# A change to a kernel

A Trainium2 kernel in Tile. Each change is traced through the code before it is run; then its result is given, and at the end why.

## The inputs

From the reference program:

~~~python
D_MODEL = 1024
BATCH = 1
SEQ = 512
DEPTH = 2
N_MIXERS = 4
HEAD_DIM = 64
ROPE_THETA = 500000.0
ROT_DIM = HEAD_DIM // 4
Q_BLOCK = 128
A_HEADS = 16
A_KV_HEADS = 4
A_WINDOW = 128
B_HEADS = 16
B_Q_RANK = 384
B_KV_RANK = 256
B_NOPE = 64
B_ROPE = 32
B_V = 64
C_HEADS = 16
C_KV_HEADS = 4
C_CMP_LEN = 32
C_CMP_STRIDE = 16
C_CMP_HIDDEN = 128
C_SEL_LEN = 64
C_N_SEL = 16
C_WINDOW = 512
D_HEADS = 8
D_SUB = 64
M_GROUPS = 4
M_PER_GROUP = 8
M_EXPERTS = M_GROUPS * M_PER_GROUP
M_TOPK = 2
M_HIDDEN = 512
LN_EPS = 1e-5
RMS_EPS = 1e-6
D_MIX = D_MODEL
N_GROUPS = 4
GROUP_WIDTH = D_MIX // N_GROUPS
N_HEADS_GROUP = GROUP_WIDTH // HEAD_DIM
CONF_KERNEL = 31
SHORT_KERNEL = 3
FFN_KERNEL = 3
D_FF = 2816
BLOCK_Q = 128
RET_CHUNK = 128
ROPE_BASE = 10000.0
NORM_EPS = 1e-6
N_IN_SLICES = 12
D_IN = N_IN_SLICES * GROUP_WIDTH
_drawn_inputs = setup_inputs
def setup_inputs(seed=0):
    out = dict(first_inputs(seed))
    for name, value in second_inputs(seed + 1).items():
        if name != "x":
            out[name + "_2"] = value
    return out
def setup_inputs(seed=0):
    import zlib
    import numpy as np
    out = dict(_drawn_inputs(seed))
    spreads = {}
    factors = {'b_q_norm': 7.01, 'b_kv_norm': 3.987, 'conf_dw_b_2': 2.848, 'conf_ln_b_2': 5.999}
    for name, (base, spread) in spreads.items():
        noise = np.random.default_rng([zlib.crc32(name.encode()), seed]).standard_normal(out[name].shape)
        drawn = base * np.exp(spread * noise) if base else spread * noise
        out[name] = jnp.asarray(drawn.astype(out[name].dtype))
    for name, factor in factors.items():
        out[name] = (out[name] * factor).astype(out[name].dtype)
    return out
~~~

## The kernel

This version passes the check below. Parts that the changes do not touch are left out, as marked.

~~~python
import math
from contextlib import ExitStack
import numpy as np
import concourse.bass as bass
import concourse.tile as tile
from concourse import mybir
from concourse.bass import ds
F32 = mybir.dt.float32
F32R = mybir.dt.float32r
BF16 = mybir.dt.bfloat16
I32 = mybir.dt.int32
U32 = mybir.dt.uint32
# ... lines 13 to 16 left out
T = 512
D = 1024
NT = 4
BIG = 1.0e30
LOW = -3.0e38
ALPHA = (2 * 2) ** 0.25
LN_EPS = 1e-5
RMS_EPS = 1e-6
NE = 32
CAP = 64
NB = 36
NWT = 17
OVERFLOW = True
FF = 2816
FP = 14
PREP = {"a": (1, 0, 5, 8), "b": (1, 0, 3, 8), "mix": (2, 1, 5, 12), "mixout": (1, 0, 4, 14), "ffn": (1, 1, 8, 8), "ffnout": (2, 0, 6, 12)}
FL = 2
AS = 4
SB_PLAN = (0, 0, ("s", 6), (2, 0), 0, 1, (2, 2), 1, (3, 3), 1, (1, 2), 0, (2, 3), 0, (1, 3), 1, (2, 3), 1, (4, 3))
def host_constants():
    c = {}
    f = np.float32
    pos = np.arange(T, dtype=f)
    def rope_table(inv):
        ang = (pos[:, None] * inv[None, :].astype(f)).astype(f).astype(np.float64)
# ... lines 42 to 61 left out
    c["t_iota"] = np.broadcast_to(np.arange(1, CAP + 1, dtype=f), (128, CAP)).copy()
    c["t_desc"] = np.broadcast_to(np.arange(8, 0, -1, dtype=f), (128, 8)).copy()
# ... lines 64 to 70 left out
    for h in range(4):
        lg = math.log1p(-2.0 ** (-5.0 - h))
        dec.append(np.where(x >= 0, np.exp(np.maximum(x, 0) * lg) * 0.125, 0.0))
    c["t_decay"] = np.stack(dec).astype(f)
    return c
class XT:
    def __init__(self, b, n):
        self.tiles = []
        self.grow(b, n)
    def grow(self, b, n):
        for i in range(0, n, 2):
            if n - i >= 2:
                self.tiles.append((b.bt([128, 2, T], F32R, "xh"), b.bt([128, 2, T], F32R, "xl")))
            else:
                t = b.bt([128, 2, T], F32R, "xhl")
                self.tiles.append((t[:, 0:1], t[:, 1:2]))
    def pair(self, k):
        return self.tiles[k // 2]
    def __getitem__(self, k):
        h, l = self.tiles[k // 2]
        return h[:, k % 2], l[:, k % 2]
class Build:
    def __init__(self, tc, I, out, ctx):
        self.tc, self.nc, self.I, self.out = tc, tc.nc, I, out
        nc = self.nc
        pool = lambda n, **k: ctx.enter_context(tc.tile_pool(name=n, bufs=1, **k))
        self.cst = pool("cst")
        self.bigp = pool("bigp")
        self.wtp = pool("wtp")
        self.smp = pool("smp")
# ... lines 101 to 107 stand in the diff
        self.mhalf = self.cst.tile([128, 1], F32, name="mhalf")
        self.junk = self.cst.tile([128, 512], BF16, name="junk")
        nc.vector.memset(self.mhalf, -0.5)
        self.tq, self.pre_q, self.deferred = [], iter(()), []
        self.bg = iter(())
# ... lines 113 to 123 left out
    def nm(self, p):
        self.n += 1
        return f"{p}{self.n}"
    def bt(self, shape, dt=F32, name="b"):
        self.live += 1
        assert self.live <= NB, "big slots"
        return self.bigp.tile(shape, dt, name=self.nm(name), tag="big", bufs=NB)
    def free(self, n=1):
        self.live -= n
        assert self.live >= 0
        self.pump()
    def wt(self, shape, dt=F32, name="w"):
        return self.wtp.tile(shape, dt, name=self.nm(name), tag="wt", bufs=NWT)
    def sm(self, cols, name="s"):
        if cols <= 16:
            return self.smp.tile([128, cols], F32, name=self.nm(name), tag="sm", bufs=32)
        return self.smp.tile([128, cols], F32, name=self.nm(name), tag="sml", bufs=5)
    def ps(self, shape, name="p", dt=F32):
        return self.psp.tile(shape, dt, name=self.nm(name), tag="ps", bufs=8)
    def push(self, specs, cap):
        self.queue.extend((sp, cap) for sp in specs)
        self.pump()
    def recap(self, cap):
        self.queue = [(sp, cap) for sp, _ in self.queue]
        self.pump()
    def pump(self):
# ... lines 150 to 156 stand in the diff
            self.stream += cost
            st = self.bigp.tile(shape, F32, name=self.nm("st"), tag="big", bufs=NB)
            for dst, src in parts:
                self.nc.sync.dma_start(dst(st), src)
            self.ready.append([st, split, cost, 0])
    def split(self, e, eng=None):
        nc = self.nc
        assert self.live < NB, "big slots"
        st, _, _, _ = e
        shape = list(st.shape)
        hi = self.bigp.tile(shape, F32R, name=self.nm("hi"), tag="big", bufs=NB)
        lo = self.bigp.tile(shape, F32R, name=self.nm("lo"), tag="big", bufs=NB)
# ... lines 169 to 171 left out
    def part(self, name):
        self.prep_as = PREP[name]
        self.recap(self.prep_as[3])
    def prep(self, n=None, age=None, look=None):
        d = self.prep_as
        n, age, look = (d[i] if x is None else x for i, x in enumerate((n, age, look)))
        for e in self.ready[:look]:
            if n and e[1] and e[3] >= age:
                self.split(e)
                n -= 1
            e[3] += 1
    def take(self):
        assert self.ready, (self.live, self.stream)
        if self.ready[0][1]:
            self.split(self.ready[0], self.nc.vector)
        t, _, cost, _ = self.ready.pop(0)
        self.taken.append(cost)
        return t
    def done(self):
        n = sum(self.taken)
        self.taken = []
        self.stream -= n
        self.free(n)
# ... lines 195 to 205 left out
    def tm_block(self, xT, order, consume, n=512, lag=None, late=False, hooks={}):
# ... lines 207 to 210 left out
        for t in range(NT):
            s = slice(t * 128, (t + 1) * 128)
# ... lines 213 to 215 left out
            for i, k in enumerate(order):
# ... lines 217 to 231 left out
    def tm_block_k(self, xT, order, consume, n=512, pre=None):
        pp = [self.ps([128, 512])[:, :n] for _ in range(NT)]
        for i, k in enumerate(order):
            if i % 2 == 0:
                hi, lo = self.take()
            for t in range(NT):
                if pre and i == 0:
                    pre(t)
                s = slice(t * 128, (t + 1) * 128)
# ... lines 241 to 257 left out
    def split_to(self, *parts):
        for hi, _, src in parts:
            self.nc.scalar.activation(hi, src, AF.Copy)
        for hi, lo, src in parts:
            self.nc.vector.tensor_tensor(out=lo, in0=src, in1=hi.bitcast(F32), op=ALU.subtract)
# ... lines 263 to 269 left out
    def brow(self, *vs):
        t = self.bt([128, D], F32, "gb")
# ... lines 272 to 279 left out
    def ln_chunk(self, c, gb, between=None, st=None):
# ... lines 281 to 292 left out
        for s in (slice(0, 512), slice(512, 1024)):
            nc.vector.scalar_tensor_tensor(h[:, s], h[:, s], r, gb[1][:, s], op0=ALU.mult, op1=ALU.add)
    def rstd2(self, ss, eps):
# ... lines 296 to 298 left out
        nc.gpsimd.tensor_scalar(r, r, 1.0 / D, eps, op0=ALU.mult, op1=ALU.add)
        nc.gpsimd.tensor_tensor(r, r, self.mhalf, op=ALU.pow)
        return r
    def ln_parts(self, c, gb, su):
        nc = self.nc
        h = [self.h[c][:, q * 512:(q + 1) * 512] for q in range(2)]
        nm, v = self.sm(1), self.sm(2)
        nc.vector.tensor_scalar(nm, su[:, 0:1], su[:, 1:2], -1.0 / D, op0=ALU.add, op1=ALU.mult)
        for q in range(2):
            nc.scalar.activation(self.junk, h[q], AF.Square, bias=nm, accum_out=v[:, q:q + 1])
# ... lines 309 to 311 left out
        for q in range(2):
            nc.vector.scalar_tensor_tensor(x[q], h[q], nm, gb[0][:, q * 512:(q + 1) * 512], op0=ALU.add, op1=ALU.mult)
# ... lines 314 to 317 left out
    def t_chunk(self, srcs, c):
        nc = self.nc
        if self.xT is None:
            self.xT = XT(self, 8)
        xT = self.xT
        s = slice(c * 128, (c + 1) * 128)
        for j in range(2):
# ... lines 325 to 327 left out
            self.split_to(*((*(x[:, :, s] for x in xT.pair(4 * j + k)), p[:, k:k + 2]) for k in (0, 2)))
    def later(self, c, fn):
        self.tq.append((c, fn))
# ... lines 331 to 349 left out
        for _ in range(n):
# ... lines 351 to 353 left out
        for _ in range(n):
# ... lines 355 to 366 left out
    def specs_a(self):
# ... lines 368 to 371 left out
        for half in range(2):
            for gp in range(2):
                v = wo[gp * 512:(gp + 1) * 512, half * 512:(half + 1) * 512].rearrange("(q f d) c -> q d f c", q=2, f=4)
                for f in (0, 2):
                    o.append(([((lambda t, q=q: t[q * 64:(q + 1) * 64]), v[q][:, f:f + 2]) for q in range(2)], [128, 2, 512], True))
        return s, o
    def layer_a(self):
        nc, I = self.nc, self.I
# ... lines 380 to 383 left out
        self.push(s[:1], 20)
        for c in range(1, NT):
            nc.sync.dma_start(self.h[c], x[c * 128:(c + 1) * 128])
        self.push(s[1:4], 20)
# ... lines 388 to 390 left out
        self.push(s[4:], 16)
# ... lines 392 to 395 left out
        self.push(o, 12)
        xT = self.xT = XT(self, 8)
        kv = [self.bt([128, 2, 512], F32, "kv") for _ in range(2)]
        qq = [[self.bt([128, 2, 512], F32, "q") for _ in range(2)] for _ in range(2)]
        def eat(dst, nh):
            def f(t, p):
                d = dst[t // 2][:, t % 2]
                nc.scalar.copy(d, p)
# ... lines 404 to 409 left out
        self.split(self.ready[0], nc.vector)
# ... lines 411 to 413 left out
        for _ in self.tm_block_k(xT, k8, eat(kv, 4), pre=lambda t: arrive(t) if t >= AS else None):
# ... lines 415 to 418 left out
        kd = [self.bt([128, 2, 4, 2, 64], F32, "kd") for _ in range(2)]
# ... lines 420 to 423 left out
        kTs = [self.bt([128, 2, T], F32, "kT") for _ in range(2)]
        kT = [kTs[g // 2][:, g % 2] for g in range(4)]
        qT = []
        def tr_q(q):
            qTs = [self.bt([128, 2, T], F32, "qT") for _ in range(2)]
            qT.extend(qTs[j // 2][:, j % 2] for j in range(4))
            for j in range(4):
# ... lines 431 to 433 left out
                (nc.vector.tensor_copy if j % 2 else nc.scalar.copy)(qT[4 * q + j], p)
        def tr_k(g):
# ... lines 436 to 438 left out
            (nc.vector.tensor_copy if g % 2 else nc.scalar.copy)(kT[g], p)
# ... lines 440 to 443 left out
        for _ in q0:
            pass
        q1 = self.tm_block(xT, k8, eat(qq[1], 8))
        next(q1)
        tr_q(0)
        self.free(2)
        oT = XT(self, 4)
        scale = 0.125
        P, PT, st, out, gb = {}, {}, {}, {}, []
        def width(u):
            return 256 if u % 4 else 128
        def S_(u, mid=None):
# ... lines 456 to 459 left out
            bs = slice(b * 128, (b + 1) * 128)
            mx, nm, es, sums = self.sm(8), self.sm(8), self.sm(8), self.sm(8)
            hs = slice(8 * q, 8 * q + 8)
            P[u] = {}
            for g in range(2):
                pe = [self.ps([128, 2, 256]) for _ in range(2)]
                for m in range(2):
                    for i in range(2):
                        r = slice(i * 64, (i + 1) * 64)
                        nc.tensor.matmul(pe[i][:, m, :wd], qT[4 * q + 2 * g + m][r, bs], kT[2 * q + g][r, kb0:kb0 + wd], start=True, stop=True)
# ... lines 470 to 478 left out
            nc.vector.scalar_tensor_tensor(nm, mx, scale, sink[:, hs], op0=ALU.mult, op1=ALU.max)
            nc.vector.tensor_tensor(out=es, in0=sink[:, hs], in1=nm, op=ALU.subtract)
            nc.vector.tensor_scalar(nm, nm, -1.0, None, op0=ALU.mult)
            st[u] = nm, es, sums
        def E_(u, i):
            nm, es, sums = st[u]
            for h in range(4 * i, 4 * i + 4):
                x = P[u][h]
                nc.scalar.activation(x, x, AF.Exp, bias=nm[:, h:h + 1], scale=scale, accum_out=sums[:, h:h + 1])
            if i:
                nc.scalar.activation(es, es, AF.Exp)
        def N_(u):
            nm, es, sums = st.pop(u)
# ... lines 492 to 501 left out
        def PT_(u):
            PT[u] = []
            nkb = width(u) // 128
            for gi in range(2):
                for kb in range(nkb):
                    pt = self.ps([128, 4, 128])
                    for hh in range(4):
                        nc.tensor.transpose(pt[:, hh], P[u][4 * gi + hh][:, kb * 128:(kb + 1) * 128], self.ident)
                    y = self.wt([128, 4, 128], F32, "PT")
                    (nc.vector.tensor_copy if kb else nc.scalar.copy)(y, pt)
                    PT[u].append(y)
            del P[u]
        def PV_(u):
            q, b = u // 4, u % 4
            nkb = width(u) // 128
            po = self.ps([128, 4, 128])
            for kb in range(nkb):
                tb = b + 1 - nkb + kb
                for gi in range(2):
                    g = 2 * q + gi
                    nc.tensor.matmul(po[gi * 64:(gi + 1) * 64], kv[tb // 2][:, tb % 2, 256 + g * 64:320 + g * 64], PT[u][gi * nkb + kb],
                                     start=(kb == 0), stop=(kb == nkb - 1))
            del PT[u]
            out[u] = po
        def O_(u):
            q, b = u // 4, u % 4
            po = out.pop(u)
            bs = slice(b * 128, (b + 1) * 128)
            self.split_to(*((*(x[:, :, bs] for x in oT.pair(4 * q + k)), po[:, k:k + 2]) for k in (0, 2)))
        S_(0)
        E_(0, 0)
        E_(0, 1)
        next(q1)
        N_(0)
        S_(1)
        E_(1, 0)
        def attend():
            for u in range(8):
                if u == 2:
                    tr_q(1)
                    oT.grow(self, 4)
                    gb.extend([self.brow(I["ln_g"][0, 0]), self.brow(I["ln_b"][0, 0])])
                PT_(u)
                if u < 7:
                    E_(u + 1, 1)
                if u < 6:
                    S_(u + 2, lambda: N_(u + 1))
# ... lines 549 to 554 left out
                if u == 1:
                    for _ in q1:
                        pass
                    self.free(8)
                    self.part("a")
                yield
                PV_(u)
                if u < 6:
                    E_(u + 2, 0)
            O_(7)
            yield
        self.proj_ln(oT, gb, attend(), {6: 1, 7: 1}, 12)
        self.free(8)
    def proj_ln(self, oT, gb, side, at, nfree):
        nc = self.nc
        st = [self.sm(12) for _ in range(NT)]
        def eat(half):
            def f(t, p):
                hc = self.h[t][:, half * 512:(half + 1) * 512]
                nc.vector.scalar_tensor_tensor(hc, hc, ALPHA, p, op0=ALU.mult, op1=ALU.add)
                if half:
                    self.ln_chunk(t, gb, st=st[t])
                    self.after(t)
                else:
                    self.ln_half(t, 0, st[t])
            return f
        k8 = list(range(8))
        main = self.tm_block_k(oT, k8, eat(0))
        for i, _ in enumerate(side):
            for _ in range(at.get(i, 0)):
                next(main)
        for _ in main:
            pass
        self.free(nfree)
        self.recap(NB)
        for _ in self.tm_block(oT, k8, eat(1), hooks=self.hooks):
            pass
        self.free(2)
    def specs_moe(self, l):
        g, u, d = self.I["moe_w_gate"][l], self.I["moe_w_up"][l], self.I["moe_w_down"][l]
        s = []
        for p in range(NE // 2):
            for w in (g, u):
                for k in (0, 2, 4, 6):
                    for e in (2 * p, 2 * p + 1):
                        s.append(([(lambda t: t, w[e].rearrange("(p k) c -> p k c", k=8)[:, k:k + 2])], [128, 2, 512], False))
            for k in range(4):
                for e in (2 * p, 2 * p + 1):
                    s.append(([(lambda t: t, d[e].rearrange("(p k) c -> p k c", k=4)[:, k:k + 1])], [128, 1, 1024], False))
# ... lines 604 to 611 stand in the diff
        nc.sync.dma_start(self.wr[:, :, 4:36], I["moe_w_expert"][l].rearrange("(k p) c -> p k c", p=128))
        t = lambda n, *sh: self.rt.tile([128, NT, *sh], F32, name=self.nm(n), tag=n)
        self.rg = {n: t(n, w) for n, w in (("gl", 4), ("gy", 4), ("es", 8), ("m8", 8), ("ee", 16), ("top", 2), ("sel", 32), ("R", 32))}
        self.R = self.rg["R"]
        self.st0 = {"P": self.wt([128, NT, 2 * CAP], F32R, "P"), "px": [self.ps([128, 64, 8]) for _ in range(2)]}
        self.xr, self.pl = {}, {}
    def moe_x(self, c):
        nc = self.nc
        xs = self.xr[c] = []
        for j in range(2):
# ... lines 622 to 626 left out
            nc.scalar.copy(x, p)
            xs.append(x)
    def moe_logits(self, c):
# ... lines 630 to 636 left out
        nc.scalar.copy(lt, p)
# ... lines 638 to 640 left out
    def moe_route(self, c):
# ... lines 642 to 657 left out
        nc.scalar.copy(g["gl"][:, c], pl[:, 0:4])
# ... lines 659 to 662 left out
        ix = self.rt.tile([128, 8], U32, name=self.nm("ix"), tag="ix", bufs=4)
# ... lines 664 to 676 left out
    def moe_rank(self, c):
# ... lines 678 to 686 left out
        nc.vector.scalar_tensor_tensor(self.R[:, c:c + 2], pr, 1.0, sel[:, c:c + 2], op0=ALU.add, op1=ALU.mult)
        yield
        sh = [128, 2, 2, CAP]
        nc.vector.tensor_tensor(out=self.st0["P"][:, c:c + 2].rearrange("p c (e j) -> p c e j", e=2),
                                in0=self.R[:, c:c + 2, 0:2, None].to_broadcast(sh),
                                in1=self.iota[:, None, None, :].to_broadcast(sh), op=ALU.is_equal)
# ... lines 693 to 698 stand in the diff
        n = int(np.prod(shape[1:]))
        t = self.rt.tile([128, n], F32, name=self.nm("r"), tag="rs" if n <= 32 else "rb", bufs=5 if n <= 32 else 1)
        if len(shape) == 3:
            return t.rearrange("p (a b) -> p a b", a=shape[1])
        return t.rearrange("p (a b c) -> p a b c", a=shape[1], b=shape[2])
    def moe_weights(self):
# ... lines 705 to 730 left out
        Wt = self.rt.tile([128, NT, 32, 3], BF16, name=self.nm("Wt"), tag="Wt")
        for i in range(3):
            nc.vector.tensor_copy(Wt[:, :, :, i], w)
            if i < 2:
                nc.vector.tensor_tensor(out=w, in0=w, in1=Wt[:, :, :, i], op=ALU.subtract)
        self.Wt = Wt
    def moe_onehot(self, st):
        nc = self.nc
        P = st["P"] = self.wt([128, NT, 2 * CAP], F32R, "P")
        sh = [128, NT, 2, CAP]
        nc.vector.tensor_tensor(out=P.rearrange("p c (e j) -> p c e j", e=2), in0=st["R"][:, :, :, None].to_broadcast(sh),
# ... lines 742 to 746 left out
    def moe_pick(self, st, c, j):
        for n, src in enumerate((self.hh, self.hl)):
            self.nc.tensor.matmul(st["px"][j], st["P"][:, c], src[c][:, j * 512:(j + 1) * 512],
# ... lines 750 to 756 stand in the diff
            (nc.vector.tensor_copy if j else nc.scalar.copy)(o, i)
    def moe_gather(self, st):
# ... lines 759 to 764 left out
    def moe_back(self, st):
# ... lines 766 to 768 left out
        for c in range(NT):
            nc.tensor.matmul(pw, P16[:, c], st["W"][:, c], start=(c == 0), stop=(c == NT - 1))
        ws = self.sm(1)
        for e in range(2):
            r = slice(e * 64, (e + 1) * 64)
# ... lines 774 to 777 left out
        C = self.wt([128, NT, 128], F32R, "C")
        nc.scalar.copy(C, pc)
# ... lines 780 to 793 stand in the diff
        for k in range(0, 8, 2):
            we = [take(), take()]
            for kk in (k, k + 1):
                for e in range(2):
                    r = slice(e * 64, (e + 1) * 64)
                    nc.tensor.matmul(p[r], st["xT"][kk // 4][:, kk % 4, r], we[e][:, kk - k], start=(kk == 0), stop=(kk == 7))
# ... lines 800 to 810 left out
    def moe_hT(self, st):
# ... lines 812 to 816 left out
        nc.scalar.copy(st["hT"], p)
    def moe_down(self, st, take):
        nc = self.nc
        pd = [self.ps([128, 512]) for _ in range(2)]
        for k in range(4):
            we = [take(), take()]
            for j in range(2):
                for e in range(2):
                    r = slice(e * 64, (e + 1) * 64)
# ... lines 826 to 828 left out
        for j in range(2):
# ... lines 830 to 832 left out
            st["y"].append((yh, yl))
    def moe_combine(self, st, first, last=None):
# ... lines 835 to 850 left out
    def moe_start(self):
        nc, st = self.nc, self.st0
# ... lines 853 to 867 left out
        for c, (parts, shape, _) in enumerate(self.hs):
# ... lines 869 to 895 left out
    def moe_main(self, l, before, last):
        nc = self.nc
        np_ = NE // 2
        self.moe_start()
        sts = [{"R": self.R[:, :, 2 * p:2 * p + 2], "W": self.Wt[:, :, 2 * p:2 * p + 2]} for p in range(np_)]
        sts[0].update(self.st0)
        for p, st in enumerate(sts):
            if p == 2:
# ... lines 904 to 910 stand in the diff
            else:
                self.free(8)
                before()
            self.moe_gate(st, self.take)
            if p == 0:
                self.moe_back(st)
                self.moe_most()
            if p and p != 2:
                self.moe_combine(sts[p - 1], p == 1)
            self.moe_up(st, self.take)
            if nx:
                self.moe_gather(nx)
            self.moe_hT(st)
            if nx:
                self.moe_xT(nx)
            if p == 1:
                self.recap(24)
            self.moe_down(st, self.take)
            if p == 0:
                for c in range(NT):
                    nc.gpsimd.tensor_tensor(out=self.h[c], in0=self.hh[c].bitcast(F32), in1=self.hl[c].bitcast(F32), op=ALU.add)
        self.moe_combine(sts[-1], False, last)
    def moe_most(self):
        nc = self.nc
        m = self.sm(1)
        nc.vector.tensor_reduce(m, self.R.rearrange("p c e -> p (c e)"), axis=AX, op=ALU.max)
        p = self.ps([128, 128])
        nc.tensor.transpose(p[:1], m, self.ident)
        self.most = self.rt.tile([1, 1], I32, name=self.nm("mi"), tag="mi")
        nc.vector.tensor_reduce(self.most, p[:1], axis=AX, op=ALU.max)
    def moe_overflow(self, l):
        nc, tc, I = self.nc, self.tc, self.I
        x = self.bigp.tile([128, 1024], F32, name=self.nm("Rx"), tag="big", bufs=NB)
        R = x[:, 0:128].rearrange("p (c e) -> p c e", c=NT)
        Wt, wx = (x[:, i:i + 192].bitcast(BF16).rearrange("p (c e k) -> p c e k", c=NT, k=3) for i in (128, 320))
        most = nc.values_load(self.most[0:1, 0:1], min_val=0, max_val=T)
        with tc.If(most > CAP):
            nc.vector.tensor_copy(R, self.R)
            nc.vector.tensor_copy(Wt, self.Wt)
            with tc.For_i(0, (T - 1) // CAP, 1):
                nc.vector.tensor_scalar(R, R, float(-CAP), None, op0=ALU.add)
                with tc.For_i(0, NE // 2, 1) as p:
                    def dyn():
# ... lines 954 to 958 left out
                        v = I["moe_w_down"][l].rearrange("(a two) (p k) c -> a two p k c", two=2, k=4)
                        for k in range(4):
# ... lines 961 to 974 stand in the diff
                    self.moe_gate(st, take)
                    self.moe_up(st, take)
# ... lines 977 to 980 left out
                    nc.vector.tensor_copy(tmp[:, :, 0:30], R[:, :, 2:32])
                    nc.vector.tensor_copy(tmp[:, :, 30:32], R[:, :, 0:2])
                    nc.vector.tensor_copy(R, tmp)
                    nc.vector.tensor_copy(wx[:, :, 0:30], Wt[:, :, 2:32])
                    nc.vector.tensor_copy(wx[:, :, 30:32], Wt[:, :, 0:2])
                    nc.vector.tensor_copy(Wt, wx)
    def specs_b(self):
        I = self.I
# ... lines 989 to 991 left out
        for i in range(4):
# ... lines 993 to 996 left out
            g.append((parts, [128, 2, 2, 4, 64], True))
        o = self.spec_tm(I["b_w_o"][0], 0) + self.spec_tm(I["b_w_o"][0], 512)
        return a, g, o
    def start_b(self):
        nc, I = self.nc, self.I
# ... lines 1002 to 1005 left out
        cq, ckv = XT(self, 3), XT(self, 2)
# ... lines 1007 to 1013 left out
        def down(t):
            self.flush(t)
            s = slice(t * 128, (t + 1) * 128)
# ... lines 1017 to 1021 left out
            for b in (1, 0) if t else (0, 1):
# ... lines 1023 to 1027 left out
                if b:
                    nc.scalar.copy(c1[:, :128], pp[1][:, :128])
# ... lines 1030 to 1043 left out
            def rest():
# ... lines 1045 to 1050 left out
                self.split_to(*((*(y[:, :, s] for y in x.pair(k)), src)
# ... lines 1052 to 1054 left out
        for t in range(NT):
            rest.append(down(t))
# ... lines 1057 to 1061 left out
        self.free(8)
        self.b0 = rt, cq, ckv, pkr, rest[3]
    def layer_b(self):
        nc, I = self.nc, self.I
        for _ in self.down:
# ... lines 1067 to 1072 left out
        ring = [self.bt([128, 2, T], F32, "kr") for _ in range(2)]
        def q_step(g, t, ws):
            if t == 0:
                Q[g] = [self.bt([128, 2, 2, 192], F32, "q") for _ in range(2)]
                ws += [self.take(), self.take()]
            s = slice(t * 128, (t + 1) * 128)
# ... lines 1079 to 1086 left out
            nc.scalar.copy(d.rearrange("p j (x d) -> p j x d", d=64)[:, :, 0:3:2],
# ... lines 1088 to 1097 left out
        def k_step(u, ws):
            if u % 2 == 0:
                ws.append(self.take())
# ... lines 1101 to 1108 left out
        def v_step(g, t, ws):
            hi, lo = ws[0]
            if t == 0:
                V[g] = self.bt([128, NT, 4, 64], F32, "v")
            s = slice(t * 128, (t + 1) * 128)
# ... lines 1114 to 1120 left out
            (nc.scalar.copy if t % 2 else nc.vector.tensor_copy)(V[g][:, t].rearrange("p h d -> p (h d)"), p)
# ... lines 1122 to 1133 left out
        def fill():
            for g in range(4):
                yield from group(g)
            self.free(5)
# ... lines 1138 to 1140 left out
        def T_(u):
            qT[u] = []
            for i in range(2):
# ... lines 1144 to 1149 left out
                qT[u].append(x[:m])
            if u % 2:
                del Q[u // 2]
                self.free(2)
        def blocks(big, small, i):
            return [big[:, 896:1024], small[:, 256 * i:256 * i + 256], big[:, 512:896], big[:, 0:512]]
        def S_(u):
# ... lines 1157 to 1160 left out
            for i in range(2):
                big = self.bt([128, D], F32, "P")
                p2, p3 = self.ps([128, 512]), self.ps([128, 512])
                src = [p2[:, 384:512], p1[:, 256 * i:256 * i + 256], p2[:, 0:384], p3]
                dst = blocks(big, small, i)
# ... lines 1166 to 1175 left out
                P[u].append(dst)
# ... lines 1177 to 1191 left out
                        nc.vector.tensor_scalar(x, x, r, None, op0=ALU.mult)
        def PT_(u):
            PT[u] = self.transpose_causal(P.pop(u))
            self.free(2)
        def PV_(u):
            po = self.causal_pv(PT.pop(u), lambda kb, i: V[u // 2][:, kb, 2 * (u % 2) + i])
            self.split_to((*oT[u], po))
            if u % 2:
                del V[u // 2]
                self.free(1)
        next(fl), next(fl)
        rest3()
        for i in range(2):
            nc.scalar.copy(ring[1][:64, i], pkr[:64])
            nc.vector.tensor_copy(ring[0][64:96, i], pkr[64:96])
        for _ in range(8):
            next(fl)
        self.free(1)
        T_(0)
        st = S_(0)
        E_(0, *st)
        T_(1)
        for _ in range(4):
            next(fl)
        N_(0, st[1])
        oT = XT(self, 0)
        def attend():
            for u in range(8):
                if u % 2 == 0:
                    oT.grow(self, 2)
                if u < 7:
                    st = S_(u + 1)
                PT_(u)
                if u < 7:
                    E_(u + 1, *st)
                for i in range(5):
# ... lines 1228 to 1232 left out
                yield
                PV_(u)
            self.free(2)
            yield
        gb = [self.brow(I["ln_g"][1, 0]), self.brow(I["ln_b"][1, 0])]
        self.proj_ln(oT, gb, attend(), {6: 2, 7: 1}, 0)
        self.free(8)
    def load_mix_params(self, l):
        I = self.I
        raw = self.wt([128, 256], F32, "raw")
        n = 0
        for name in ("conf_dw_w", "conf_dw_b", "conf_ln_g", "conf_ln_b", "ret_norm_g", "sc_conv_w"):
            v = I[name + "_2"][l]
# ... lines 1246 to 1253 left out
    def columns(self, n, blocks, tag):
# ... lines 1255 to 1259 left out
        t = self.rt.tile([128, blocks, n], F32, name=self.nm("cp"), tag=tag)
# ... lines 1261 to 1273 left out
    def pre_start(self, c):
# ... lines 1275 to 1280 left out
        def parts():
# ... lines 1282 to 1285 left out
            if c == NT - 1:
                self.free(1)
# ... lines 1288 to 1290 left out
        for _ in range(n):
# ... lines 1292 to 1298 left out
    def post_norm(self, g, src, c, ss, sg):
# ... lines 1300 to 1303 left out
        nc.vector.tensor_scalar(ss[:, 2:3], ss[:, 0:1], ss[:, 1:2], 1.0 / D, op0=ALU.add, op1=ALU.mult)
        r = self.rstd(ss[:, 2:3], RMS_EPS)
        self.pre_finish(1)
        for s, y in ((slice(0, 512), sg), (slice(512, 1024), x)):
# ... lines 1308 to 1310 left out
    def fm_split(self, n, consume):
        ws = [self.take() for _ in range(n)]
        pp = [self.ps([128, T]) for _ in range(n)]
        for s in (slice(0, 256), slice(256, 512)):
            self.flush(1 if s.start == 0 else 3)
            xT = self.xT
            for i, ((hi, lo), p) in enumerate(zip(ws, pp)):
# ... lines 1318 to 1335 left out
    def mix(self, l):
        nc, I = self.nc, self.I
# ... lines 1338 to 1344 left out
        mT = XT(self, 0)
        mT.tiles = [None] * 4
        def put(k, hi_src, lo_eng=None):
            if mT.tiles[k // 2] is None:
                mT.tiles[k // 2] = (self.bt([128, 2, T], F32R, "mh"), self.bt([128, 2, T], F32R, "ml"))
# ... lines 1350 to 1353 left out
        def eat_c(i, p):
            if i < 2:
                x = self.wt([128, T], F32, "ci")
                nc.scalar.activation(x, p, AF.Tanh, scale=0.5)
                cin.append(x)
# ... lines 1359 to 1361 left out
        def taps():
            for m in range(2):
                a, x = self.wt([128, T], F32, "acc"), cin[m]
                acc.append(a)
# ... lines 1366 to 1372 left out
        xT = self.xT
        self.bg = taps()
        sqk = [self.bt([128, 2, T], F32, "sqk") for _ in range(2)]
        vs = self.bt([128, NT, 256], F32, "vs")
        rqt = [self.bt([128, NT, 256], F32, "rqt")]
        def sb(j):
# ... lines 1379 to 1382 left out
            for b in (3, 2, 0, 1):
                for i in range(2):
                    r = slice(i * 64, (i + 1) * 64)
                    nc.tensor.matmul(src[i][b], qT[r, b * 128:(b + 1) * 128], kT[r, :(b + 1) * 128], start=True, stop=True)
            part = lambda big, small, i: [big[:, 896:1024], small[:, i], big[:, 512:896], big[:, 0:512]]
            z, u, m = [], [], []
            for i in range(2):
                zb.append(self.bt([128, D], F32, "z"))
                z.append(part(zb[i], zs, i))
# ... lines 1392 to 1397 left out
            ub = [self.bt([128, D], F32, "u") for _ in range(2)]
# ... lines 1399 to 1436 left out
        S = [sb(0), sb(1)]
# ... lines 1438 to 1477 left out
        def ret(j):
# ... lines 1479 to 1486 left out
            S = []
            for i in range(2):
                big = self.bt([128, D], F32, "S")
# ... lines 1490 to 1494 left out
            po = self.causal_pv(S, lambda kb, i: vr[:, kb, (2 * j + i) * 64:(2 * j + i + 1) * 64])
# ... lines 1496 to 1575 left out
        R = [ret(0), ret(1)]
# ... lines 1577 to 1579 left out
        next(R[0])
        self.free(2)
        self.fm(xT, sc_c)
        next(R[0])
        self.fm(xT, sc_h)
        next(R[0])
        next(R[1])
        self.fm(xT, sc_h)
        next(R[0])
        next(R[1])
        self.fm(xT, r_g)
        next(R[1])
# ... lines 1592 to 1594 left out
        next(R[1])
# ... lines 1596 to 1603 left out
        self.free(8 + 3)
# ... lines 1605 to 1607 left out
        self.free(8)
    def out_norm(self, xT, order, g, parts=None):
# ... lines 1610 to 1619 left out
        def eat0(t, p):
            sss.append(self.sm(3))
            sg.append(self.post_half(gpost, add(0, t, p), t, sss[t]))
        def eat1(t, p):
# ... lines 1624 to 1629 left out
            if self.pre is not None:
                self.deferred.append(go)
        for _ in self.tm_block_k(xT, order, eat0):
            pass
        if parts is not None:
            self.free(2)
        for _ in self.tm_block(xT, order, eat1, lag=3, late=True):
            pass
        self.free(1 if parts is None else 3)
    def transpose_causal(self, P):
# ... lines 1640 to 1642 left out
        for i in range(2):
            for kbs in ((0,), (1, 3), (2,)):
# ... lines 1645 to 1657 left out
                (nc.scalar.copy if (kbs[0] + i) % 2 else nc.vector.tensor_copy)(x[:, :o], p[:, :o])
        return PT
    def causal_pv(self, PT, v):
        po = self.ps([128, T])
        for kb in range(NT):
            for i in range(2):
                self.nc.tensor.matmul(po[i * 64:(i + 1) * 64, kb * 128:], v(kb, i), PT[i][kb], start=(kb == 0), stop=(kb == NT - 1))
        return po
    def specs_ffn(self, l):
        I = self.I
# ... lines 1668 to 1673 left out
    def ffn(self, l):
        nc, I = self.nc, self.I
# ... lines 1676 to 1678 left out
        def eat(m):
            def g(p):
# ... lines 1681 to 1684 left out
                cc.append(y)
# ... lines 1686 to 1691 left out
                t = self.bt([128, 2, T], F32R, "a")
                aT[m - 22] = t[:, 0], t[:, 1]
                self.split_to((t[:, 0], t[:, 1], a))
# ... lines 1695 to 1700 left out
        f = [[self.bt([128, 2, 512], F32, "f") for _ in range(2)] for _ in range(2)]
        def put(half):
            def g(t, p):
                nc.scalar.copy(f[half][t // 2][:, t % 2], p)
# ... lines 1705 to 1708 left out
        self.free(FP)
# ... lines 1710 to 1712 left out
        self.free(8)
# ... lines 1714 to 1717 left out
        self.free(22 - FP)
    def run(self):
        nc, I = self.nc, self.I
        def to_moe(l):
# ... lines 1722 to 1731 stand in the diff
        def to_next(c):
            if c == 0:
                self.xT = None
            self.pre_start(c)
        for l in range(2):
# ... lines 1737 to 1741 left out
            def before():
                if l == 0:
                    a, g, o = self.specs_b()
                    self.xT = XT(self, 8)
                    self.down = self.start_b()
                    self.push(a, 12)
                    self.push(g, 16)
                    self.push(o, 8)
                else:
                    a, b, o = self.specs_mix(0)
                    self.push(a, 10)
                    self.push(b + o, 8)
# ... lines 1754 to 1757 left out
            def last(c, su):
# ... lines 1759 to 1809 left out
                if c == NT - 1:
                    self.pre_q = iter(())
                    self.free(2)
            self.moe_main(l, before, last)
        for l in range(2):
# ... lines 1815 to 1817 left out
            self.push(a + b, 8)
            self.push(o, 8)
            self.mix(l)
            if l == 0:
                self.pre = I["norm_mix_pre_2"][1]
                a, b, o = self.specs_mix(1)
                self.push(a + b + o, 8)
# ... lines 1825 to 1831 left out
def kernel(**inputs):
# ... lines 1833 to 1835 left out
    arrays, aps = {}, {}
    given = {n: np.ascontiguousarray(inputs[n]) for n in _INS}
    given.update(host_constants())
    for name, a in given.items():
        arrays[f"in_{name}_dram"] = a
        aps[name] = nc.dram_tensor(f"in_{name}_dram", a.shape, mybir.dt.from_np(a.dtype), kind="ExternalInput").ap()
    out = nc.dram_tensor("out_0_dram", (1, T, D), F32, kind="ExternalOutput").ap()
    with tile.TileContext(nc) as tc:
        with ExitStack() as ctx:
            Build(tc, aps, out, ctx).run()
    r = _run(nc, [arrays], core_ids=[0])
    return r.results[0]["out_0_dram"]
~~~

## The check

Each version is built for the chip and then run in the instruction-level simulator with its race detector on. The run must end, and the outputs must be finite and agree with the reference within bounds. A version can fail by a data race, a semaphore race, a deadlock, NaN or inf, wrong values, a read of memory that it has not written, or a refusal by the build. The simulator fills memory that was never written with NaN and refuses most reads of bytes that still belong to an earlier tile. Tile gives a tile its slot at its first write; tiles of one tag take their slots in the order in which the code first writes them, while other ready work may be reordered; a deadlock over slots is found when the kernel is built. The race detector takes semaphore waits and drains, with what follows from them, as order. Queue order serves between TensorE's matmuls and transposes, except in the row-tile case below; on another engine it does not order a compute instruction's write after an earlier compute instruction's read, whatever the distance. It also counts as data races, when nothing orders them, two engines on one PSUM bank and 32-partition quadrant, reads included; two matmuls from different row tiles of one tiling mode into one bank and quadrant; and two Pool instructions in which different Q7 cores both read or both write the same 16 partitions, the cores being counted from each operand's start partition. A wait on an engine's compute instruction covers its earlier compute instructions. Most reads of SBUF or PSUM bytes last written under another tensor's name are refused, padding included.

## Change 1, to the kernel above

~~~diff
--- before.py
+++ after.py
@@ -101,7 +101,7 @@
         self.rt = pool("rt")
         self.psp = pool("psp", space=PSUM)
         ctx.enter_context(tc.manual_schedule())
-        self.live = self.stream = self.n = 0
+        self.live = self.stream = self.n = self.held = 0
         self.queue, self.ready, self.taken = [], [], []
         self.prep_as = PREP["a"]
         self.h = [self.cst.tile([128, D], F32, name=f"h{c}") for c in range(NT)]
@@ -150,7 +150,7 @@
         while self.queue:
             (parts, shape, split), cap = self.queue[0]
             cost = 2 if split else 1
-            if self.live + cost + split > NB or self.stream + cost > cap:
+            if self.live + cost + split > NB - self.held or self.stream + cost > cap:
                 return
             self.queue.pop(0)
             self.live += cost
@@ -604,8 +604,7 @@
         return s
     def moe_begin(self, l):
         nc, I = self.nc, self.I
-        self.hh = [self.bt([128, D], F32R, "hh") for _ in range(NT)]
-        self.hl = [self.bt([128, D], F32R, "hl") for _ in range(NT)]
+        self.hh, self.hl = [], []
         self.wr = self.wt([128, 8, 64], F32, "wr")
         nc.gpsimd.memset(self.wr[:, :, 36:64], 0.0)
         nc.sync.dma_start(self.wr[:, :, 0:4], I["moe_w_group"][l].rearrange("(k p) c -> p k c", p=128))
@@ -693,6 +692,8 @@
         yield
     def moe_parts(self, c):
         nc = self.nc
+        self.hh.append(self.bt([128, D], F32R, "hh"))
+        self.hl.append(self.bt([128, D], F32R, "hl"))
         nc.scalar.activation(self.hh[c], self.h[c], AF.Copy)
         nc.gpsimd.tensor_tensor(out=self.hl[c], in0=self.h[c], in1=self.hh[c].bitcast(F32), op=ALU.subtract)
     def rtile(self, shape):
@@ -750,7 +751,7 @@
                                   start=(c == 0 and n == 0), stop=(c == NT - 1 and n == 1))
     def moe_xg(self, st, j):
         nc = self.nc
-        if j == 0:
+        if "xg" not in st:
             st["xg"] = [self.wt([128, 4, 128], F32, "xg") for _ in range(2)]
         for kh in range(2):
             o, i = st["xg"][kh][:, :, j * 64:(j + 1) * 64], st["px"][j][:, :, kh * 4:(kh + 1) * 4].rearrange("s p k -> s k p")
@@ -780,14 +781,13 @@
         st.update(ws=ws, C=C)
     def moe_xT(self, st):
         nc = self.nc
-        st["xT"] = []
+        if "xT" not in st:
+            st["xT"] = [self.wt([128, 4, 128], F32, "xT") for _ in range(2)]
         for kh in range(2):
             p = self.ps([128, 4, 128])
             for k in range(4):
                 nc.tensor.transpose(p[:, k], st["xg"][kh][:, k], self.ident)
-            x = self.wt([128, 4, 128], F32, "xT")
-            (nc.vector.tensor_copy if kh else nc.scalar.copy)(x, p)
-            st["xT"].append(x)
+            (nc.vector.tensor_copy if kh else nc.scalar.copy)(st["xT"][kh], p)
     def moe_in(self, st, take):
         nc = self.nc
         p = self.ps([128, 512])
@@ -904,7 +904,7 @@
                 self.moe_combine(sts[p - 1], False)
                 if OVERFLOW:
                     self.moe_overflow(l)
-                self.recap(28)
+                self.recap(NB - 8)
             nx = sts[p + 1] if p + 1 < np_ else None
             if nx:
                 self.moe_onehot(nx)
@@ -961,14 +961,16 @@
                             for e in range(2):
                                 yield v[ds(p, 1), e, :, k:k + 1], [128, 1, 1024]
                     it = dyn()
-                    dy = [self.bigp.tile([128, 1024], F32, name=self.nm("dy"), tag="big", bufs=NB) for _ in range(2)]
+                    dy = [self.bigp.tile([128, 1024], F32, name=self.nm("dy"), tag="big", bufs=NB) for _ in range(4)]
+                    xg, xT = ([t[:, 512 * i:512 * i + 512].rearrange("p (k c) -> p k c", k=4) for i in range(2)] for t in dy[2:])
+                    dy = dy[:2]
                     def take():
                         src, shape = next(it)
                         dy.append(dy.pop(0))
                         t = dy[-1].rearrange("p (k c) -> p k c", k=shape[1])
                         nc.sync.dma_start(t, src.rearrange("a p k c -> (a p) k c"))
                         return t
-                    st = {"R": R[:, :, 0:2], "W": Wt[:, :, 0:2]}
+                    st = {"R": R[:, :, 0:2], "W": Wt[:, :, 0:2], "xg": xg, "xT": xT}
                     self.moe_onehot(st)
                     self.moe_gather(st)
                     self.moe_xT(st)
@@ -1722,10 +1724,12 @@
             def f(c):
                 if c == 0:
                     self.moe_begin(l)
+                    self.held = 4
                     s = self.specs_moe(l)
                     self.hs = s[16:20]
-                    self.push(s[:16] + s[20:], 28)
+                    self.push(s[:16] + s[20:], NB - 8)
                 if c > 1:
+                    self.held -= 2
                     self.moe_parts(c - 2)
             return f
         self.hooks = {}
~~~

### Trace

1. The hunks, in order.
 - `self.held = 0` is a new Python counter.
 - `pump` compares `live + cost + split` with `NB - self.held`.
 - `moe_begin` makes `hh`, `hl` empty lists, and `moe_parts` appends two "big" tiles per chunk.
 - `moe_xg` allocates `xg` (tag "wt") only if the dict lacks it. `moe_xT` does the same for `xT`, with both tiles named before the loop.
 - `recap(28)` becomes `recap(NB - 8)`, and so does the push cap.
 - `moe_overflow` takes four "big" tiles instead of two. The last two are viewed as `xg` and `xT`, and the dict carries them.
 - `to_moe` sets `held = 4` at c == 0 and lowers it by 2 at c == 2 and c == 3.

2. Constants. `NB = 36`, and no hunk changes it, so `NB - 8` is 28, the old number. Both cap edits leave the values as they were. `bt` counts in `live` and asserts `live <= NB`; `pump` counts each stream tile. `moe_overflow` calls `self.bigp.tile(...)` directly, so its tiles are not in `live` but do compete for the same 36 slots.

3. Can the later allocation of `hh`/`hl` trip the assert "big slots"? In layer a, during the second half of `proj_ln`, live holds oT 8, gb 2 and at most the four remaining wo specs at cost 2, so 18. At c == 0 `held = 4`, and the push fills to 32 at most. At c == 2 `held` is 2, and `moe_parts(0)` raises live to at most 34. Pumps then stop at 34. At c == 3 `held` is 0, and `moe_parts(1)` raises it to at most 36. No pump stands between `self.held -= 2` and the `bt` calls. The assert holds here.

4. The other two chunks are presumably handled in `moe_start` (its lines are left out). By then `free(2)` and `free(8)` have run, and the stream is bounded by 28. Four hh/hl tiles plus 28 make 32, and four more make 36. That meets the limit exactly, provided nothing else is live, which is the same bound as before (8 + 28). Layer b ends `proj_ln` with `nfree` 0 and then `self.free(8)`, so the sum is the same.

5. Does the append order match the index? `self.hh[c]` is used right after the append, so calls must come as c = 0, 1, 2, 3. The hook gives 0 and 1. The later calls are in lines left out, and nothing printed contradicts the order. Tile gives the slot at the first write, by the ScalarE copy for `hh` and by GpSimd for `hl`. Both operands are in SBUF, so GpSimd is legal.

6. `moe_xg`: the main path's `st` has no "xg" at its first call, so it allocates once, and the second j finds it. Each pair has its own dict from `sts`, so no pair sees another's tile. `moe_xT`: two `wt` tiles are named first, then written kh = 0, 1, which is the old first-write order. Nothing changes in the "wt" ring for the main path.

7. Views in the overflow: `t[:, 512*i:512*i+512].rearrange("p (k c) -> p k c", k=4)` gives [128, 4, 128] F32, two per 1024-column tile, which fits. The generator is consumed by the unpacking before `dy = dy[:2]`, and `dy[2:]` is taken from the list of four. `take()` then rotates only the first two. Shapes agree with `st["xT"][kk // 4][:, kk % 4, r]` and `st["xg"][kh][:, k]`. Each view is wholly written (both j halves; both kh) before it is read, under its own tile's name.

8. Slots during the overflow. It needs Rx 1 and dy 4, hence 5 uncounted "big" tiles, against 3 before. Rx carries `R` and `wx` over the whole outer loop, while in each trip `xg`/`xT` and the two weight buffers are used in one body. How many of the 36 are taken by others at that point?

9. `hh`, `hl`: 8 tiles. `moe_pick` reads them for each later pair's gather, and the `free(8)` stands in the branch without `nx`, at the last pair. So all 8 are held at p == 2.

10. The stream. Each pair consumes 8 + 8 + 8 = 24 tiles of cost 1, and the queue holds 16 pairs less four tiles, so it is far from empty. The cap is 28 until `if p == 1: self.recap(24)`, just before the down projection of p == 1. That `recap` pumps nothing if the stream is above 24. The down projection then takes 4 × 2 = 8 tiles. From 28 the count falls, and the pump that follows `done` refills until `stream + 1 > 24`, so to 24. The live bound allows it (8 + 24 = 32 ≤ 36, `held` being 0). These 24 are DMA'd ahead and are consumed only by `moe_gate` and later calls, after the overflow.

11. Sum at p == 2: 8 + 24 = 32 held, so 4 slots are spare. The old need was 3 and fitted with one left. The new need is 5, giving 37 against 36.

12. Could one of the 32 be released before the fifth tile's first write? The stream tiles' readers come later in code than the `tc.If`, which is scheduled as one unit. `hh`/`hl` have readers in the gathers of pairs 3 to 15, likewise later. Rx is still read at the end of the outer loop by `nc.vector.tensor_copy(tmp[:, :, 0:30], R[:, :, 2:32])`. The two `dy` weight tiles are read by `moe_gate` onward and rewritten by `take`, after `xg` and `xT` are first written within the body. The two tiles for `xg` and `xT` are read by `moe_xT` and `moe_gate`. In code order Rx, the `xg` tile, the `xT` tile and the first weight buffer fill the four spare slots, and the second weight buffer waits for a release that lies behind it.

13. One reservation: the `done()` calls in the down projection are in lines left out. If the last two taken tiles were still counted but already read, the real total would be 35. The printed accounting gives no sign of that, since `take` and `done` pair per group. Whether the overflow runs at run time does not matter, because slots are assigned when the kernel is built.

14. Weighing: the accounting through `held`, the views and the dict tests close. The unchanged `recap(24)` beside two more uncounted "big" tiles leaves 37 tiles wanting 36 slots on every schedule. The first failure expected is a slot cycle found by the build, a deadlock.

Verdict before the run: it deadlocks (chance of passing: 14 in 100).

### Result

The version deadlocked.

~~~text
DeadlockException: Deadlock detected!
Tile Rx539_2473 (needed by I-2488, BassTileConditionalBlock from kernel.py::947) is waiting for a slot of tag 'big' of pool 'bigp' (bufs=36); only 32 of that tag's slots are held (by hh343_1720, hh356_1775, hh387_1882, hh394_1903, hl344_1721, hl357_1776, hl388_1883, hl395_1904, st469_2217, st470_2219, st471_2225, st472_2227, st480_2250, st481_2252, st482_2258, st483_2260, st484_2266, st485_2268, st486_2274, st487_2276, st498_2317, st499_2319, st500_2325, st501_2327, st502_2333, st503_2335, st504_2341, st505_2343, st523_2421, st524_2423, st525_2429, st526_2431), but this control-flow block can' [cut]
If the tiles on a line above must be live at the same time, raise bufs= for their tag or give some of them another tag.
  line 1847, in kernel: with tile.TileContext(nc) as tc:
~~~

## Trying a fix

Steps 8 to 12 found this fault. The message lists 8 `hh`/`hl` and 24 `st` tiles, 32 of 36 slots, while `Rx539_2473` and four `dy` tiles need five. `self.recap(24)` must leave those slots free; a likely "big" tile among the left-out lines justifies a sixth.

~~~diff
--- before.py
+++ after.py
@@ -925,5 +925,5 @@
                 self.moe_xT(nx)
             if p == 1:
-                self.recap(24)
+                self.recap(22)
             self.moe_down(st, self.take)
             if p == 0:
~~~

The last down projection before the overflow takes 8 tiles, so a stream of 28 falls to 20 and refills only to 22. With `hh` and `hl` that is 30, leaving six slots for the five printed tiles. The one spare matches the old 32 + 3. Fewer weights are loaded ahead, but 20 or more stay ready. The remaining risk is a fault behind the deadlock: the new views of `xg` and `xT`, or layer 1. Chance of passing: 84 in 100.

The patched version passed the check.

The run confirms that a cap of 22 lets the build place the block's tiles, the views of `xg` and `xT` included. Nothing printed shows whether the run entered the `tc.If`, so it does not show that the views were exercised there; the patched version was not run on a chip. It cures the fault and keeps the whole change. It gives up two weight tiles loaded ahead. The sixth slot was a guess at left-out lines: 23 would leave the five printed tiles room, and was not tried. Raising `NB` is another place, if space allows.

## Why change 1 failed

The rule, from the code and the message: the tiles that `moe_overflow` takes straight from `self.bigp.tile(...)` are seen by neither `live` nor `pump`, so the prefetch cap in force before the block must leave them room. The tiles already held are still to be read after the `tc.If` and cannot make way. Before the change the block used `Rx` and two `dy`, and 8 + 24 + 3 = 35 of 36 protected it.

On a chip. The build stops while the instructions are being ordered, so no program exists and nothing reaches a chip.

The trace in hindsight. The forecast was right. Steps 8 to 11 decided it, and the message confirms their count of held tiles.

Step 12 has two false details. The first is "the second weight buffer waits for a release". The message has `Rx` itself waiting, with none of the block's tiles placed. The shortage is the same. The second is that `Rx` is read "at the end of the outer loop": the line `nc.vector.tensor_copy(tmp[:, :, 0:30], R[:, :, 2:32])` stands in the body of the inner loop over `NE // 2`, so it runs in every inner trip; `Rx` lives over both loops all the same.

The result settles the doubt in step 13: the real total held was 32, not 30, so no weight tile had been released early. Steps 4, 5 and 13 leaned on left-out lines of `moe_start` and the `done()` calls. The bookkeeping of `held` in step 3 was not contradicted, and the patched version passed with it unchanged.

To carry over. When tiles are moved into a pool tag by direct `tile` calls that a hand-kept counter does not see, add the tiles held across the control-flow block to all the tiles of that tag that the block itself uses. Check that the prefetch cap in force just before it leaves that many slots.
